# Block mixing gated recurrence, convolution and attention, then a product-key expert layer

A Trainium2 kernel in Tile, and a series of changes to it. Each change is traced through the code, then its result is given.

The kernel modulates its inputs, forms three mixing branches (gated recurrence, convolution, attention), projects their merged result and ends in a product-key expert layer. Most weights arrive through `wload`, which splits each into a high and a low part (`whi`, `wlo`), and `mm3` sums three matmuls of such parts in PSUM. The middle section runs `project`, `moments1`, `normalise`, `turn1`, `modulate` and `parts1` over four 128-row blocks in the order `BLOCKS = (1, 2, 3, 0)`, filling `thl`. The first expert products in `us` are formed from the columns of `thl` that blocks 1 to 3 fill and passed through a Gelu into `arun`. Tile pools own the SBUF and PSUM slots, and Tile derives the waits between engines and DMAs from the tile accesses.

## The inputs

The reference program's inputs, by name, type and shape:

~~~text
x: float32 [1, 512, 1024]
c: float32 [1, 1024]
ctx: float32 [1, 256, 1024]
c_ctx: float32 [1024]
w_ada: float32 [1, 1024, 6144]
b_ada: float32 [1, 6144]
w_in: float32 [1, 1024, 12288]
hg_lb_logits: float32 [1, 2, 1024]
hg_norm_g: float32 [1, 128]
w_hg_o: float32 [1, 1024, 1024]
conv_dw: float32 [1, 31, 1024]
conv_b: float32 [1, 1024]
conv_ln_g: float32 [1, 1024]
conv_ln_b: float32 [1, 1024]
w_conv_o: float32 [1, 1024, 1024]
att_qn_g: float32 [1, 128]
att_kn_g: float32 [1, 128]
w_att_o: float32 [1, 1024, 1024]
w_out: float32 [1, 1024, 1024]
ln1_g: float32 [1, 1024]
ln1_b: float32 [1, 1024]
peer_wq: float32 [1, 1024, 2048]
peer_k1: float32 [1, 128, 128]
peer_k2: float32 [1, 128, 128]
peer_u: float32 [1, 16384, 1024]
peer_v: float32 [1, 16384, 1024]
ln2_g: float32 [1, 1024]
ln2_b: float32 [1, 1024]
~~~

## The kernel

This version passes the check below. Parts that the changes do not touch are left out, as marked.

~~~python
from contextlib import ExitStack
from functools import partial
import numpy as np
import concourse.bass as bass
import concourse.tile as tile
from concourse import mybir
from concourse.masks import make_identity
F32 = mybir.dt.float32
F32R = mybir.dt.float32r
I32 = mybir.dt.int32
U32 = mybir.dt.uint32
U8 = mybir.dt.uint8
BF16 = mybir.dt.bfloat16
F16 = mybir.dt.float16
GS = 2.0 ** 15
AF = mybir.ActivationFunctionType
ALU = mybir.AluOpType
AX = mybir.AxisListType
PSUM = bass.MemoryType.PSUM
T, TC, D, KT = 512, 256, 1024, 8
NB, NBC = T // 128, TC // 128
H = 8
NCAND = 50
TOPK = 16
EPS = 1e-6
ALPHA = 2 ** 0.25
TINY = float(np.finfo(np.float32).tiny)
LEVELS = (1, 2, 4, 8, 16, 32, 64)
Z_Q, Z_FF, Z_FB, Z_I, Z_G, Z_CA, Z_CG, Z_AQ, Z_AK, Z_AV, Z_MG = 0, 8, 16, 24, 32, 40, 48, 56, 64, 68, 72
# ... lines 30 to 32 left out
    def cols(w, n):
        w = w.reshape(KT, 128, w.shape[-1] // n, n)
        return np.ascontiguousarray(w.transpose(2, 1, 0, 3))
    def part(v):
        return np.ascontiguousarray(v.reshape(-1, 128).T)
# ... lines 38 to 83 left out
def body(tc, I, O):
    nc = tc.nc
    V, A, P, G = nc.vector, nc.scalar, nc.tensor, nc.gpsimd
    def ap3(t, off, *dims):
        a = t[:]
        return bass.AP(tensor=a.tensor, offset=a.offset + off, ap=[list(a.ap[0])] + [list(d) for d in dims])
    def rowbc(src, n):
        return bass.AP(tensor=src.tensor, offset=src.offset, ap=[[0, 128], [1, n]])
    es = ExitStack()
    const = es.enter_context(tc.tile_pool(name="const", bufs=1))
    wes = ExitStack()
    wp = es.enter_context(tc.tile_pool(name="w", bufs=8))
    pms_ = ExitStack()
    pmm = pms_.enter_context(tc.tile_pool(name="pmm", bufs=3, space=PSUM))
    ident = const.tile([128, 128], F32, name="ident")
    make_identity(nc, ident)
    ones = const.tile([128, 1], F32, name="ones")
    V.memset(ones, 1.0)
    mhalf = const.tile([128, 8], F32, name="mhalf")
    V.memset(mhalf, -0.5)
    def wload(src, subs=(V, V), raw=None):
        raw = wp.tile([128, KT, 128], F32, name="wraw", bufs=3) if raw is None else raw
        if src is not None:
            nc.sync.dma_start(raw, src)
        his, los = [], []
        for i in range(2):
            r = raw[:, 4 * i:4 * i + 4, :]
            hi = wp.tile([128, 4, 128], F32R, name="whi")
            A.activation(hi, r, AF.Copy)
            lo = wp.tile([128, 4, 128], F32R, name="wlo")
            subs[i].tensor_sub(lo, r, hi.bitcast(F32))
            his.append(hi)
            los.append(lo)
        return his, los
    def split(hi, lo, src):
        A.activation(hi, src, AF.Copy)
        V.tensor_sub(lo, src, hi.bitcast(F32))
    def mm3(out, l, r, first, last):
        (lh, ll), (rh, rl) = l, r
        P.matmul(out, ll, rh, start=first, stop=False)
        P.matmul(out, lh, rl, start=False, stop=False)
        P.matmul(out, lh, rh, start=False, stop=last)
    def projT(out, w, x):
        for k in range(KT):
            mm3(out, [a[k // 4][:, k % 4, :] for a in w], [a[:, k, :] for a in x], k == 0, k == KT - 1)
    def pspow(out, ps, mul, tmp):
        V.tensor_scalar(tmp, ps, mul, EPS, op0=ALU.mult, op1=ALU.add)
        G.tensor_tensor(out, tmp, mhalf[:, :tmp.shape[-1]], op=ALU.pow)
    mod = const.tile([128, 48, 2], F32, name="mod")
    silc = const.tile([128, KT, 2], F32, name="silc")
    bada = const.tile([128, 48], F32, name="bada")
    cc = const.tile([128, KT, 2], F32, name="cc")
# ... lines 136 to 139 left out
    silp = const.tile([128, KT, 4], F32R, name="silp")
    V.tensor_copy(silp[:, :, 0:2], silc)
    V.tensor_sub(silp[:, :, 2:4], silc, silp[:, :, 0:2].bitcast(F32))
    comb = const.tile([128, 2], F32, name="comb")
    V.tensor_add(comb[:4, :], ident[:4, 0:2], ident[:4, 2:4])
    def ada_src(t, q_):
        return I['w_ada'][t, :, q_ * 2:q_ * 2 + 2, :].rearrange("p k (a e) -> p (k a) e", e=128)
    def ada(t, pool, row, rbufs, weights, fine=False):
        ps = pmm.tile([128, 512], F32, name="mm")
# ... lines 149 to 157 left out
        row = pool.tile([128, 512], F32, name=row, bufs=rbufs)
        V.tensor_copy(row[:4, :], ps[:4, :])
        yield
        pt = pmm.tile([128, 4, 2], F32, name="mm")
# ... lines 162 to 169 left out
    xp = es2.enter_context(tc.tile_pool(name="xp", bufs=1))
    xhl = [xp.tile([128, KT, T], F32R, name=n) for n in ("xh", "xl")]
    cxs = ExitStack()
    cx = cxs.enter_context(tc.tile_pool(name="cx", bufs=1))
    chl = [cx.tile([128, KT, TC], F32R, name=n) for n in ("ch", "cl")]
    css = ExitStack()
    cst = css.enter_context(tc.tile_pool(name="cst", bufs=1))
    masks = cst.tile([128, 7, 128], U8, name="masks")
    hgn = cst.tile([128, 1], F32, name="hgn")
    nc.scalar.dma_start(hgn, I['hg_g'])
    dw = cst.tile([128, KT, 31], F32, name="dw")
    nc.scalar.dma_start(dw, I['dw'])
    chan = {}
    for n in ('cb', 'clg', 'clb'):
        chan[n] = cst.tile([128, KT], F32, name=n)
        nc.scalar.dma_start(chan[n], I[n])
    hcs = ExitStack()
    hc = hcs.enter_context(tc.tile_pool(name="hc", bufs=1))
    og = hc.tile([128, H, T], F32, name="og")
    u = hc.tile([128, KT, T], F32, name="u")
    mx = ExitStack()
    mixp = mx.enter_context(tc.tile_pool(name="mixp", bufs=KT + 1, side="right"))
    usum = mixp.tile([128, T], F32, name="mix")
    mix = [mixp.tile([128, T], F32, name="mix") for _ in range(KT)]
    hs = ExitStack()
    hp = hs.enter_context(tc.tile_pool(name="hp", bufs=2))
    psc = hs.enter_context(tc.tile_pool(name="psc", bufs=2, space=PSUM))
    pms = hs.enter_context(tc.tile_pool(name="pms", bufs=3, space=PSUM))
    ET = mybir.EngineType
# ... lines 199 to 202 left out
    TABLE = {'hg': 'w_hg_o', 'conv': 'w_conv_o', 'att': 'w_att_o'}
    LOWS = {'in': (V, G), 'hg': (V, G), 'conv': (V, G), 'att': (V, V)}
    def source(kind, *i):
        if kind == 'ada':
            return I['w_adaT'][i[0]].rearrange("p (k e) -> p k e", e=128), None
        if kind == 'u':
            return I['uT'][i[0]].rearrange("p (k e) -> p k e", e=128), (V, G)
        return I[TABLE.get(kind, 'w_in')][i[0]], LOWS[kind]
    def want(*ws):
        for w in ws:
            todo.append(w)
    def run(*gens):
        for g in gens:
            for _ in g:
                pass
    loaded = []
    def preload():
        raw = wp.tile([128, KT, 128], F32, name="wraw", bufs=3)
        nc.sync.dma_start(raw, source(*todo[len(loaded)])[0])
        loaded.append(raw)
    def fetch_next(n=3):
        if todo and len(ready) < n:
            w = todo.pop(0)
            src, subs = source(*w)
            if w[0] == 'ada':
                raw = wp.tile([128, KT, 128], F32, name="wraw", bufs=3)
                nc.sync.dma_start(raw, src)
                ready.append((w, raw))
                return
            ready.append((w, wload(None, subs, loaded.pop(0)) if loaded else wload(src, subs)))
    def feed(*w):
        fetch_next(1)
        tag, t_ = ready.pop(0)
        assert tag == w, (tag, w)
        return t_
# ... lines 238 to 253 left out
    def fetch_raw(n):
        while queue and len(raws) < n:
            t, q_ = queue.pop(0)
            name = ("KS", "QP", "S", "KS", "QP", "S", "F")[(t * 4 + q_) % 7]
            raw = hp.tile([128, KT, 128], F32, name=name, bufs=1 if name == "F" else 2)
            nc.sync.dma_start(raw, ada_src(t, q_))
            raws.append(raw)
    def fetch_inputs(ks, *srcs):
        for src, dst, n in srcs:
            nc.sync.dma_start(dst[:, ks[0]:ks[-1] + 1, :n], I[src][:, ks[0]:ks[-1] + 1, :])
    def ada_weights(q_):
        fetch_raw(7)
        return wload(None, (V, V) if not queue and not raws[1:] else (V, G), raws.pop(0))
    def modulated(src, dst, hl, j, n, ks):
        for k in range(ks[0], ks[-1] + 2):
# ... lines 269 to 272 left out
            if k - 1 in ks:
                E = G if n == T and k in (4, 7) else V
# ... lines 275 to 277 left out
    def go(*gens):
        for g in gens:
            next(g, None)
    def chain(gens):
        for g in gens:
            yield from g
    def product(ps, w, x, step):
        for k in range(KT):
            mm3(ps, [a[k // 4][:, k % 4, :] for a in w], [a[:, k, :] for a in x], k == 0, k == KT - 1)
            if k % step == step - 1 and k < KT - 1:
                yield
# ... lines 289 to 291 left out
    SEG = ((xhl, NB, 2), (chl, NBC, 4))
    def inputs(h):
        w = feed('in', Z_I + h)
        parts = []
        for x, n, step in SEG:
            ps = pmm.tile([128, T], F32, name="mm")
            yield from product(ps[:, :n * 128], w, x, step)
            iT = hp.tile([128, T], F32, name="sg")
            A.activation(iT[:, :n * 128], ps[:, :n * 128], AF.Copy)
            parts.append((iT, n))
            yield
        hd[h].V = []
        for iT, n in parts:
            pt = pms.tile([128, n, 128], F32, name="ms")
            for b in range(n):
                P.transpose(pt[:, b, :], iT[:, b * 128:(b + 1) * 128], ident)
            v = hp.tile([128, n, 128], F32, name=f"V{n}", bufs=2 if n == NB else 1)
            A.activation(v, pt, AF.Copy)
            hd[h].V.append(v)
            yield
    def gates(ps, h, d, f, k, n):
        s = hp.tile([128, T], F32, name="sg")
        A.activation(s[:, :n], ps, AF.Sigmoid)
        A.activation(f, s[:, :n], AF.Identity, scale=omlb[:, d, h:h + 1], bias=lb[:, d, h:h + 1])
        V.tensor_scalar(f, f, TINY, None, op0=ALU.max)
        s = hp.tile([128, T], F32, name="sg")
        A.activation(s[:, :n], ps, AF.Sigmoid, scale=-1.0)
        A.activation(k, s[:, :n], AF.Copy, scale=omlb[:, d, h:h + 1])
    def direction(h, d):
        x_ = hd[h]
        if d == 0:
            x_.F = hp.tile([128, 2, T], F32, name="F", bufs=1)
            x_.KS = hp.tile([128, 2, T], F32, name="KS")
            x_.S = hp.tile([128, 2, NB, 128], F32, name="S")
        w = feed('in', (Z_FF, Z_FB)[d] + h)
        ps = pmm.tile([128, T], F32, name="mm")
        yield from product(ps[:, :TC], w, chl, 4)
        fc = hp.tile([128, TC], F32, name="fc", bufs=1)
        kc = hp.tile([128, TC], F32, name="kc", bufs=1)
        gates(ps[:, :TC], h, d, fc, kc, TC)
        sc = hp.tile([128, TC + 1], F32, name="scan", bufs=1)
        if d == 0:
            V.memset(sc[:, TC:TC + 1], 1.0)
            V.tensor_tensor_scan(ap3(sc, TC - 1, [-1, TC]), ap3(fc, TC - 1, [-1, TC]), ap3(fc, TC - 1, [-1, TC]),
                                 initial=1.0, op0=ALU.mult, op1=ALU.bypass)
            V.tensor_mul(kc, kc, sc[:, 1:])
        else:
            V.memset(sc[:, 0:1], 1.0)
            V.tensor_tensor_scan(sc[:, 1:], fc, fc, initial=1.0, op0=ALU.mult, op1=ALU.bypass)
            V.tensor_mul(kc, kc, sc[:, :TC])
        yield
        ps = pmm.tile([128, T], F32, name="mm")
        p_ = product(ps, w, xhl, 2)
        for _ in range(3):
            next(p_)
            yield
        next(p_, None)
        pt = pms.tile([128, NBC, 128], F32, name="ms")
        for b in range(NBC):
            P.transpose(pt[:, b, :], kc[:, b * 128:(b + 1) * 128], ident)
        kt = hp.tile([128, NBC, 128], F32, name="kct", bufs=1)
        A.activation(kt, pt, AF.Copy)
        yield
        yield from p_
        gates(ps, h, d, x_.F[:, d, :], x_.KS[:, d, :], T)
        yield
        ps = pms.tile([128, 128], F32, name="ms")
        for b in range(NBC):
            P.matmul(ps, kt[:, b, :], x_.V[1][:, b, :], start=b == 0, stop=b == NBC - 1)
        V.tensor_copy(x_.S[:, d, 0 if d == 0 else NB - 1, :], ps)
        yield
    def query(h):
        x_ = hd[h]
        w = feed('in', Z_Q + h)
        ps = pmm.tile([128, T], F32, name="mm")
        yield from product(ps, w, xhl, 2)
        s = hp.tile([128, T], F32, name="sg")
        A.activation(s, ps, AF.Sigmoid)
        x_.q = hp.tile([128, T], F32, name="q", bufs=1)
        V.tensor_mul(x_.q, ps, s)
        yield
        x_.KM = hp.tile([128, T], F32, name="KM")
        V.tensor_add(x_.KM, x_.KS[:, 0, :], x_.KS[:, 1, :])
        x_.QP = hp.tile([128, 2, T], F32, name="QP")
# ... lines 376 to 379 left out
    def diagonal(h):
        x_ = hd[h]
        x_.scT = hp.tile([128, NB, 128], F32, name="scT")
        ps = psc.tile([128, NB, 128], F32, name="sc")
        for b in range(NB):
            P.matmul(ps[:, b, :], x_.KM[:, b * 128:(b + 1) * 128], x_.q[:, b * 128:(b + 1) * 128], start=True, stop=True)
        A.activation(x_.scT, ps, AF.Copy)
    def keys_of(h, li):
        x_, w_ = hd[h], LEVELS[li]
        x_.KM = hp.tile([128, T], F32, name="KM")
        A.activation(x_.KM[:].rearrange("p (b x i) -> p b x i", x=2, i=w_),
                     ap3(x_.KS, 0, [2 * w_, T // w_ // 2], [T + w_, 2], [1, w_]), AF.Copy)
    def level(h, li):
        x_, w_ = hd[h], LEVELS[li]
        x_.ps = psc.tile([128, NB, 128], F32, name="sc")
        for b in range(NB):
            P.matmul(x_.ps[:, b, :], x_.KM[:, b * 128:(b + 1) * 128],
                     ap3(x_.QP, T + b * 128, [2 * w_, 64 // w_], [w_ - T, 2], [1, w_]), start=True, stop=True)
    def wider_keys(h, li):
        x_, w_ = hd[h], LEVELS[li]
        n = T // w_
        o = ap3(x_.KS, 0, [T + w_, 2], [2 * w_, n // 2], [1, w_])
        V.tensor_tensor(o, o, ap3(x_.tot, 1, [n - 1, 2], [2, n // 2], [0, w_]), op=ALU.mult)
    def wider_queries(h, li):
# ... lines 404 to 407 left out
        nt = hp.tile([128, 2, n // 2], F32, name=f"tot{w_}", bufs=1)
# ... lines 409 to 411 left out
    def states(h):
        x_ = hd[h]
        Vx = x_.V[0]
        KT_ = hp.tile([128, 6, 128], F32, name="KTt", bufs=1)
        for d in range(2):
            pt = pms.tile([128, 3, 128], F32, name="ms")
# ... lines 418 to 422 left out
        ps = [pms.tile([128, 3, 128], F32, name="ms") for _ in range(2)]
# ... lines 424 to 431 left out
        x_.oT = pms.tile([128, NB, 128], F32, name="ms")
# ... lines 433 to 436 left out
        sq = hp.tile([128, T], F32, name="sg")
        A.activation(sq, x_.oT, AF.Square)
        yield
        st = pms.tile([128, NB], F32, name="ms")
        for b in range(NB):
            P.matmul(st[:, b:b + 1], sq[:, b * 128:(b + 1) * 128], ones, start=True, stop=True)
        t1 = hp.tile([128, NB], F32, name="st1")
        rs = hp.tile([128, NB], F32, name="st2")
# ... lines 445 to 448 left out
        bc = pms.tile([128, NB, 128], F32, name="ms")
# ... lines 450 to 453 left out
    def out_gate(h):
        w = feed('in', Z_G + h)
        ps = pmm.tile([128, T], F32, name="mm")
        yield from product(ps, w, xhl, 2)
        s = hd[h].sg = hp.tile([128, T], F32, name="q", bufs=1)
        A.activation(s, ps, AF.Sigmoid)
        V.scalar_tensor_tensor(s, ps, hgn, s, op0=ALU.mult, op1=ALU.mult)
        yield
    def conv(j):
        ps = pmm.tile([128, T], F32, name="mm")
        yield from product(ps, feed('in', Z_CG + j), xhl, 2)
        s = hp.tile([128, T], F32, name="sg")
        A.activation(s, ps, AF.Sigmoid)
        yield
        ps = pmm.tile([128, T], F32, name="mm")
        yield from product(ps, feed('in', Z_CA + j), xhl, 2)
        up = hd[j].up = hp.tile([128, T + 30], F32, name="up", bufs=1)
# ... lines 471 to 486 left out
    def merge_gate(j):
        w = feed('in', Z_MG + j)
        ps = pmm.tile([128, T], F32, name="mm")
        yield from product(ps, w, xhl, 2)
        A.activation(mix[j], ps, AF.Sigmoid)
        yield
    def norm():
        bc = pms.tile([128, T], F32, name="ms")
        P.matmul(bc, ones[:, 0:1].to_broadcast([128, 128]), usum, start=True, stop=True)
        qsum = hp.tile([128, T], F32, name="scT")
        last = None
        for j in range(KT):
            uj = u[:, j, :]
            V.scalar_tensor_tensor(uj, bc, -1.0 / D, uj, op0=ALU.mult, op1=ALU.add)
            sq = hp.tile([128, T], F32, name="KM")
# ... lines 502 to 508 left out
        st = pms.tile([128, NB], F32, name="ms")
        for b in range(NB):
            P.matmul(st[:, b:b + 1], qsum[:, b * 128:(b + 1) * 128], ones, start=True, stop=True)
        t1 = const.tile([128, NB], F32, name="lt")
        rs = const.tile([128, NB], F32, name="lrs")
        pspow(rs, st, 1.0 / D, t1)
        yield
        uhl.extend([mp.tile([128, KT, T], F32R, name="uhi"), hc.tile([128, KT, T], F32R, name="og")])
        bc = pst.tile([128, NB, 128], F32, name="bc")
# ... lines 518 to 522 left out
        for j in range(KT):
# ... lines 524 to 526 left out
            s = mp.tile([128, T], F32, name="ms", bufs=2)
# ... lines 528 to 558 left out
    lbl = cst.tile([128, 2, H], F32, name="lbl")
    nc.scalar.dma_start(lbl, I['lbl'])
    levels = hp.tile([128, 128], F32, name="fc", bufs=1)
# ... lines 562 to 564 left out
    lbe = cst.tile([128, 2, H], F32, name="lbe")
# ... lines 566 to 585 left out
    lbp = cst.tile([128, 2, H], F32, name="lbp")
    V.reciprocal(lbp, lbe)
    V.tensor_mul(lbp, lbp, lbe)
    lb = cst.tile([128, 2, H], F32, name="lb")
    V.tensor_sub(lb, lbp, lbp)
    omlb = cst.tile([128, 2, H], F32, name="omlb")
# ... lines 592 to 642 left out
    mp = ms.enter_context(tc.tile_pool(name="mp", bufs=1))
    pst = ms.enter_context(tc.tile_pool(name="pst", bufs=2, space=PSUM))
    ohl = [mp.tile([128, KT, T], F32R, name=n) for n in ("ohi", "olo")]
# ... lines 646 to 648 left out
    for j in range(KT):
        ps = pmm.tile([128, T], F32, name="mm")
# ... lines 651 to 659 left out
    for j in range(KT):
        ps = pmm.tile([128, T], F32, name="mm")
# ... lines 662 to 665 left out
        s = mp.tile([128, T], F32, name="ms", bufs=2)
        A.activation(s, ps, AF.Sigmoid)
        ps = pmm.tile([128, T], F32, name="mm")
# ... lines 669 to 680 left out
    oat = oats.enter_context(tc.tile_pool(name="oat", bufs=1)).tile([128, H, T], F32, name="oat")
    ats = ExitStack()
    pmm = ats.enter_context(tc.tile_pool(name="pmm", bufs=2, space=PSUM))
    ap_ = ats.enter_context(tc.tile_pool(name="ap", bufs=2))
    pss = ats.enter_context(tc.tile_pool(name="pss", bufs=2, space=PSUM))
    ppt = ats.enter_context(tc.tile_pool(name="ppt", bufs=2, space=PSUM))
    cosT = ap_.tile([128, T], F32, name="cosT", bufs=1)
    sinT = ap_.tile([128, T], F32, name="sinT", bufs=1)
    swap = ap_.tile([128, 128], F32, name="swap", bufs=1)
    qng = ap_.tile([128, 2], F32, name="qng", bufs=1)
# ... lines 691 to 694 left out
    identr = ap_.tile([128, 128], F32R, name="identr", bufs=1)
    V.tensor_copy(identr, ident)
    SC = 128 ** -0.5
    def square(ps, n):
        sq = ap_.tile([128, T], F32, name="asq", bufs=3)
        A.activation(sq[:, :n * 128], ps[:, :n * 128], AF.Square)
        return sq
    def stat(*sqs):
        st = pmm.tile([128, 8], F32, name="mm")
# ... lines 704 to 708 left out
        t1 = ap_.tile([128, 8], F32, name="at", bufs=2)
        rs = ap_.tile([128, 8], F32, name="ars", bufs=5)
        pspow(rs[:, :i], st[:, :i], 1.0 / 128, t1[:, :i])
        return rs
    def rope(out, zg):
        rot = pmm.tile([128, T], F32, name="mm")
        P.matmul(rot, swap, zg, start=True, stop=True)
        r = ap_.tile([128, T], F32, name="asq", bufs=3)
        V.tensor_mul(r, rot, sinT)
        V.tensor_mul(out, zg, cosT)
        V.tensor_add(out, out, r)
    def bcast1(cols, n):
        bc = pmm.tile([128, NB, 128], F32, name="mm")
        for b in range(n):
            P.matmul(bc[:, b, :], cols[:, b:b + 1].to_broadcast([128, 128]), ident, start=True, stop=True)
        return bc[:].rearrange("p b t -> p (b t)")
    NS = NB + NBC
    steps = [a for j in range(32) for a in ((j,) if j % 4 < 3 else (j, None))]
    for g in range(3):
        for n, z in ((0, Z_AK + g + 1), (2, Z_AQ + 2 * g + 2), (3, Z_AV + g + 1), (2, Z_AQ + 2 * g + 3), (3, None)):
            want(*[('ada', a) for a in steps[:n] if a is not None])
            del steps[:n]
            if z is not None:
                want(('in', z))
    mg = [('in', Z_MG + 16 + j) for j in range(KT)]
    for n, m in ((2, 0), (3, 1), (3, 2), (2, 3)):
        want(*[('ada', a) for a in steps[:n] if a is not None])
        del steps[:n]
        want(*(mg[m:m + 1] if m < 3 else mg[3:]))
    want(*[('att', j) for j in range(KT)], ('u', 0), ('u', 1))
    kTs, Vas = {}, {}
    qT = [ap_.tile([128, T], F32R, name=n, bufs=1) for n in ("qh", "ql")]
    PT = [ap_.tile([128, NS, T], F32R, name=n, bufs=1) for n in ("PTh", "PTl")]
    SEG = ((xhl, NB, 0), (chl, NBC, NB))
    def key(g):
        kT = kTs[g] = [ap_.tile([128, T + TC], F32R, name=n) for n in ("kh", "kl")]
        w = feed('in', Z_AK + g)
        zs = []
        for x, n, o_ in SEG:
            ps = pmm.tile([128, T], F32, name="mm")
# ... lines 749 to 752 left out
            zg = ap_.tile([128, T], F32, name="zg", bufs=3)
            A.activation(zg[:, :n * 128], ps[:, :n * 128], AF.Copy, scale=qng[:, 1:2])
            zs.append((zg, square(ps, n)))
            yield
        rs = stat(*[(sq, n) for (x, n, o_), (zg, sq) in zip(SEG, zs)])
        yield
        for (x, n, o_), (zg, sq) in zip(SEG, zs):
            k_ = ap_.tile([128, T], F32, name="qT", bufs=2)[:, :n * 128]
            if n == NB:
                rope(k_, zg)
                V.tensor_mul(k_, k_, bcast1(rs[:, :NB], n))
            else:
                V.tensor_mul(k_, zg[:, :n * 128], bcast1(rs[:, NB:], n)[:, :n * 128])
            sl = slice(o_ * 128, (o_ + n) * 128)
            split(kT[0][:, sl], kT[1][:, sl], k_)
            yield
    def value(g):
        Va = Vas[g] = [ap_.tile([128, NS, 128], F32R, name=n) for n in ("vh", "vl")]
        w = feed('in', Z_AV + g)
        vs = []
        for x, n, o_ in SEG:
            ps = pmm.tile([128, T], F32, name="mm")
# ... lines 775 to 778 left out
            vT = ap_.tile([128, T], F32, name="zg", bufs=3)
# ... lines 780 to 782 left out
        for (x, n, o_), vT in zip(SEG, vs):
            pt = pmm.tile([128, NB, 128], F32, name="mm")
# ... lines 785 to 789 left out
    def query(h):
        w = feed('in', Z_AQ + h)
        ps = pmm.tile([128, T], F32, name="mm")
# ... lines 793 to 796 left out
        zg = ap_.tile([128, T], F32, name="zg", bufs=3)
# ... lines 798 to 800 left out
        qt = ap_.tile([128, T], F32, name="qT", bufs=2)
# ... lines 802 to 808 left out
    def begin(h):
        split(qT[0], qT[1], qs[h][1])
    pb, sb = {}, {}
    def scores(h, b):
        S = sb[b] = pss.tile([128, T + TC], F32, name="S")
        for sl in (slice(0, T), slice(T, T + TC)):
            mm3(S[:, sl], [t_[:, b * 128:(b + 1) * 128] for t_ in qT], [t_[:, sl] for t_ in kTs[h // 2]], True, True)
    def softmax(h, b):
        rs = qs[h][0]
        S = sb.pop(b)
        m = ap_.tile([128, 1], F32, name="smax")
        V.tensor_reduce(m, S, axis=AX.X, op=ALU.max)
        V.tensor_scalar(m, m, rs[:, b:b + 1], -1.0, op0=ALU.mult, op1=ALU.mult)
        p_ = ap_.tile([128, T + TC], F32, name="P")
        sm = ap_.tile([128, 1], F32, name="ssum")
        A.activation(p_, S, AF.Exp, scale=rs[:, b:b + 1], bias=m, accum_out=sm)
        pb[b] = p_, sm
    def norm(h, b):
        p_, sm = pb[b]
        V.reciprocal(sm, sm)
        V.tensor_scalar(p_, p_, sm, None, op0=ALU.mult)
    def turn(b):
        p_ = pb.pop(b)[0]
        for q_ in range(2):
            pt = ppt.tile([128, 3, 128], F32, name="pt")
# ... lines 834 to 838 left out
    def out(h):
        ps = pmm.tile([128, T], F32, name="mm")
        for s_ in range(NS):
            mm3(ps, [t_[:, s_, :] for t_ in Vas[h // 2]], [t_[:, s_, :] for t_ in PT], s_ == 0, s_ == NS - 1)
        A.activation(oat[:, h, :], ps, AF.Copy)
# ... lines 844 to 860 left out
    def do(f, *x):
        f(*x)
        yield
    silb = oat[:, 6:8, :].rearrange("p a t -> p (a t)")
    nc.scalar.dma_start(silb, rowbc(I['c_row'], D))
    for i in range(2):
        sgb = ap_.tile([128, T + TC], F32, name="P")[:, :T]
# ... lines 868 to 897 left out
    def mgate(j):
        w = feed('in', Z_MG + 16 + j)
        ps = pmm.tile([128, T], F32, name="mm")
# ... lines 901 to 904 left out
        s = ap_.tile([128, T], F32, name=("zg", "qT", "asq")[j % 3 if j < 6 else (0, 2)[j - 6]], bufs=(3, 2, 3)[j % 3 if j < 6 else (0, 2)[j - 6]])
# ... lines 906 to 909 left out
    for g in range(4):
        n = 8 * g
        if g == 3:
            slot(n, (qb,), (qb, a_, a_))
            m_ = chain([mgate(j) for j in range(KT)])
            for h in range(2):
                for i, nm in ((0, "kh"), (1, "kl")) if h == 0 else ((0, "vh"), (1, "vl")):
                    t_ = ap_.tile([128, T + TC] if h == 0 else [128, NS, 128], F32R, name=nm)
# ... lines 918 to 938 left out
    wo = [[xp.tile([128, KT, T], F32R, name=n) for n in ("xh", "xl")]]
    mh = [cx.tile([128, KT, TC], F32R, name=n) for n in ("ch", "cl")]
    mixhl = [[mh[k // 4][:, 2 * (k % 4):2 * (k % 4) + 2, :].rearrange("p a b -> p (a b)") for k in range(KT)],
             []]
    def mix_parts(j):
        mixhl[1].append(mixp.tile([128, T], F32R, name="mix"))
        split(mixhl[0][j], mixhl[1][j], mix[j])
    def wout(i):
        raw = wp.tile([128, KT, 128], F32, name="wraw", bufs=3)[:].rearrange("p (a b) e -> p a (b e)", a=2)
        k = 2 * (i % 4)
        nc.sync.dma_start(raw, I['w_out'][i // 4, :, k:k + 2, :])
        hi, lo = wo[i // 4]
        A.activation(hi[:, k:k + 2, :], raw, AF.Copy)
        for a, eng in ((0, V), (1, G)):
            eng.tensor_sub(lo[:, k + a, :], raw[:, a, :], hi[:, k + a, :].bitcast(F32))
# ... lines 954 to 956 left out
    PT = [ap_.tile([128, NS, T], F32R, name=n, bufs=1) for n in ("PTh", "PTl")]
# ... lines 958 to 961 left out
    for j in range(KT):
        if j % 2 == 0:
            wout(j // 2)
        w = feed('att', j)
        ps = pss.tile([128, T + TC], F32, name="S")[:, :T]
        for k in range(KT):
# ... lines 968 to 977 left out
    pmm = wes.enter_context(tc.tile_pool(name="pmm", bufs=3, space=PSUM))
    pus = ExitStack()
    PRE = 2
    pu = pus.enter_context(tc.tile_pool(name="pu", bufs=PRE, space=PSUM))
    ops = ExitStack()
    op = ops.enter_context(tc.tile_pool(name="op", bufs=2))
    x1 = op.tile([128, NB, D], F32, name="x1", bufs=1)
    ptr = ops.enter_context(tc.tile_pool(name="ptr", bufs=3, space=PSUM))
    x1d = tc.dram_tile([NB, 128, D], F32, name="x1d")
    lnc = op.tile([128, KT, 2], F32, name="lnc", bufs=1)
    g1 = op.tile([128, D], F32, name="g1", bufs=1)
    wo.append([op.tile([128, KT, T], F32R, name=n, bufs=1) for n in ("woh", "wol")])
    BLOCKS = (1, 2, 3, 0)
    nc.sync.dma_start(lnc, I['ln1c'])
    for b in BLOCKS:
        nc.sync.dma_start(x1[:, b, :], I['x'][b])
    for q_ in range(2):
        ps = pmm.tile([128, NB, 128], F32, name="mm")
        for i in range(4):
            P.matmul(ps[:, i, :], mod[:, 16 + q_ * 4 + i, 0:1].to_broadcast([128, 128]), ident, start=True, stop=True)
        A.activation(g1[:, q_ * 512:(q_ + 1) * 512], ps.rearrange("p a b -> p (a b)"), AF.Copy)
    gs = op.tile([128, KT], F32, name="gs", bufs=1)
    bs = op.tile([128, KT], F32, name="bs", bufs=1)
    V.tensor_scalar(mod[:, 32:40, 0], mod[:, 32:40, 0], 1.0, None, op0=ALU.add)
    V.tensor_mul(gs, lnc[:, :, 0], mod[:, 32:40, 0])
    V.tensor_mul(bs, lnc[:, :, 1], mod[:, 32:40, 0])
    V.tensor_add(bs, bs, mod[:, 24:32, 0])
    bst = {b: op.tile([128, 2, 6], F32, name=f"bst{b}", bufs=1) for b in BLOCKS}
    def project(h_, b):
        ps = pmm.tile([128, T], F32, name="mm")
        for k in range(KT):
            mm3(ps, [a[k][:, b * 128:(b + 1) * 128] for a in mixhl], [a[:, k, :] for a in wo[h_]], k == 0, k == KT - 1)
        t_ = op.tile([128, T], F32, name="t")
        sl = slice(h_ * 512, h_ * 512 + 512)
        V.tensor_mul(t_, ps, g1[:, sl])
        V.scalar_tensor_tensor(x1[:, b, sl], x1[:, b, sl], ALPHA, t_, op0=ALU.mult, op1=ALU.add)
        V.bn_stats(bst[b][:, h_, :], x1[:, b, sl])
    moms = {}
    def moments1(b):
        mv = op.tile([128, 2], F32, name="bmv")
        V.bn_aggr(mv, bst[b])
        V.tensor_scalar(mv[:, 0:1], mv[:, 0:1], -1.0, None, op0=ALU.mult)
        rs = moms[b] = op.tile([128, 2], F32, name="brs")
        pspow(rs[:, 0:1], mv[:, 1:2], 1.0, mv[:, 1:2])
        V.tensor_mul(rs[:, 1:2], rs[:, 0:1], mv[:, 0:1])
    def normalise(b):
        rs = moms[b]
        for i in range(2):
            xb = x1[:, b, i * 512:i * 512 + 512]
            A.activation(xb, xb, AF.Identity, scale=rs[:, 0:1], bias=rs[:, 1:2])
        nc.scalar.dma_start(x1d[b], x1[:, b, :])
    def turn1(b):
        xb = x1[:, b, :]
        pts = []
        for q_ in range(2):
            pt = ptr.tile([128, NB, 128], F32, name="pt")
            for i in range(4):
                j = q_ * 4 + i
                P.transpose(pt[:, i, :], xb[:, j * 128:(j + 1) * 128], ident)
            pts.append(pt)
        return pts
    def modulate(b, pts):
        tfs = []
        for q_, pt in enumerate(pts):
            tf = op.tile([128, 4, 128], F32, name="tf", bufs=4)
            for i in range(4):
                j = q_ * 4 + i
                if q_:
                    A.activation(tf[:, i, :], pt[:, i, :], AF.Identity, scale=gs[:, j:j + 1], bias=bs[:, j:j + 1])
                else:
                    V.tensor_scalar(tf[:, i, :], pt[:, i, :], gs[:, j:j + 1], bs[:, j:j + 1], op0=ALU.mult, op1=ALU.add)
            tfs.append(tf)
        return tfs
    def parts1(b, tfs):
        for q_, tf in enumerate(tfs):
            sl = (slice(None), slice(q_ * 4, q_ * 4 + 4), slice(b * 128, b * 128 + 128))
            split(thl[0][sl], thl[1][sl], tf)
    def turn_back(tfs):
        for q_, tf in enumerate(tfs):
            pt = ptr.tile([128, NB, 128], F32, name="pt")
            for i in range(4):
                P.transpose(pt[:, i, :], tf[:, i, :], ident)
            A.activation(ttok[:, q_ * 512:(q_ + 1) * 512], pt, AF.Copy)
    for i, b in enumerate(BLOCKS):
        wout(4 + i)
        project(0, b)
    thl = [xp.tile([128, KT, T], F32R, name=n) for n in ("xh", "xl")]
    for i, b in enumerate(BLOCKS[:3]):
        project(1, b)
        if i:
            pts = turn1(BLOCKS[i - 1])
        moments1(b)
        if i:
            tfs = modulate(BLOCKS[i - 1], pts)
        normalise(b)
        if i:
            parts1(BLOCKS[i - 1], tfs)
        fetch_next(4)
    project(1, 0)
    pts = turn1(3)
    moments1(0)
    tfs = modulate(3, pts)
    fetch_next(4)
    parts1(3, tfs)
    normalise(0)
    for _ in range(3):
        fetch_next(4)
    mx.close()
    x1p = es1.enter_context(tc.tile_pool(name="x1p", bufs=1, side="right"))
    ttok = x1p.tile([128, D], F32, name="ttok")
    us = [pu.tile([128, T], F32, name="pu")[:, :T - 128] for _ in range(PRE)]
    p_ = chain([product(us[i], feed('u', i), [t_[:, :, 128:] for t_ in thl], 4) for i in range(PRE)])
    go(p_)
    fetch_next(4)
    go(p_)
    pts = turn1(0)
    tfs = modulate(0, pts)
    UV = {}
    UV['q', 0] = wload(I['wq'][0], (V, G))
    parts1(0, tfs)
    run(p_)
    turn_back(tfs)
    UV['q', 1] = wload(I['wq'][1], (V, G))
    ops.close()
    cxs.close()
    NS_ = H * TOPK
    NT = 128
    TD = T - 128
    GT = 8
    GB = 24
    GN = 8
    RB = (3, 4)
    EARLY = 14
    NA = 32
    NU = 71
    AHEAD = (1, 2, 3, 3, 3, 3, 3, 1)
    thd = [t_[:, :, 128:] for t_ in thl]
    NEG = -3.0e38
    gap = es1.enter_context(tc.tile_pool(name="gap", bufs=1, side="right"))
    tks = ExitStack()
    tk = tks.enter_context(tc.tile_pool(name="tk", bufs=2))
    io8 = gap.tile([128, 128, GT], F16, name="io8")
    io1 = gap.tile([128, 128], F16, name="io1")
    arun = gap.tile([128, NA, TD], F32, name="gt")
    for i in range(PRE):
        A.activation(arun[:, i, :], us[i], AF.Gelu_apprx_tanh)
    pus.close()
    psk = tks.enter_context(tc.tile_pool(name="psk", bufs=4, space=PSUM))
    exf = tk.tile([128, NB, H, TOPK], F32, name="exf", bufs=1)
    gat = tk.tile([128, NB, H, TOPK], F32, name="gat", bufs=1)
    keys = tk.tile([128, 2, 128], F32, name="keys", bufs=1)
    nc.sync.dma_start(keys, I['k12T'])
    iraw = tk.tile([128, 128], F32, name="iraw", bufs=1)
    nc.sync.dma_start(iraw, I['iota'])
    iotaf = tk.tile([128, NCAND, TOPK], F32, name="eq", bufs=4)
    nc.sync.dma_start(iotaf, I['iotac'].rearrange("p (c k) -> p c k", k=TOPK))
    iotac = tk.tile([128, NCAND, TOPK], BF16, name="iotac", bufs=1)
    vrows = I['v'].rearrange("(a b) d -> a b d", b=128)
    def fetch(item):
        kind, i = item
        src = {'q': I['wq'], 'u': I['uT'], 'v': None}[kind]
        src = vrows[i] if kind == 'v' else src[i]
        if kind != 'q':
            src = src.rearrange("p (k e) -> p k e", e=128)
        UV[item] = wload(src, SUBS[kind])
    ad = tc.dram_tile([NU - NA, 128, TD], F32, name="ad")
    def keep(i2, ps):
        if i2 < NA:
            A.activation(arun[:, i2, :], ps, AF.Gelu_apprx_tanh)
        else:
            a_ = gap.tile([128, TD], F32, name="a", bufs=4)
            A.activation(a_, ps, AF.Gelu_apprx_tanh)
            nc.scalar.dma_start(ad[i2 - NA], a_)
    def activations(pool, name, i2):
        ps = pool.tile([128, TD], F32, name=name)
        projT(ps, UV.pop(('u', i2)), thd)
        keep(i2, ps)
    items = []
    for h in range(H):
        u0 = PRE + sum(AHEAD[:h])
        items += [('q', 2 * h), ('q', 2 * h + 1)] + [('u', u0 + i) for i in range(AHEAD[h])]
    items += [('u', i) for i in range(PRE + sum(AHEAD), NU)]
    SUBS = {'q': (G, G), 'u': (G, G)}
    pos = [2, 0]
    def ahead(n):
        while pos[0] < min(pos[1] + n, len(items)):
            fetch(items[pos[0]])
            pos[0] += 1
    late = []
    def next_item(pool, name):
        if pos[1] == len(items):
            return
        ahead(3)
        kind, i = items[pos[1]]
        pos[1] += 1
        if kind == 'u':
            activations(pool, name, i)
        else:
            ps = pool.tile([128, T], F32, name=name)
            projT(ps, UV.pop((kind, i)), thl)
            qT = tk.tile([128, T], F32, name="pq")
            A.activation(qT, ps, AF.Copy)
        while late:
            late.pop()()
        if kind == 'q':
            def scores():
                sc = psk.tile([128, NB, 128], F32, name="sk")
                for b in range(NB):
                    P.matmul(sc[:, b, :], qT[:, b * 128:(b + 1) * 128], keys[:, i % 2, :], start=True, stop=True)
                score[i] = sc
# ... lines 1188 to 1192 left out
    def equal(h, b, cf, pay):
        eb = tk.tile([128, NCAND, TOPK], BF16, name="eb", bufs=4)
        V.tensor_tensor(eb, iotac, cf[:, b:b + 1, :].to_broadcast([128, NCAND, TOPK]), op=ALU.is_equal)
        return h, b, eb, pay
    def pick(h, b, eb, pay):
        eq = tk.tile([128, NCAND, TOPK], F32, name="eq", bufs=4)
        G.tensor_tensor(eq, eb, pay[:, b, :, None].to_broadcast([128, NCAND, TOPK]), op=ALU.mult)
        return h, b, eq
    def total(h, b, eq):
        if b % 2:
            V.tensor_reduce(exf[:, b, h, :], eq[:].rearrange("p c k -> p k c"), axis=AX.X, op=ALU.add)
        else:
            for k in range(TOPK):
                ej = tk.tile([128, NCAND], F32, name="ej")
                A.activation(ej, eq[:, :, k], AF.Copy, accum_out=exf[:, b, h, k:k + 1])
    stage = [[], [], []]
    def decodes():
        new, stage[0] = stage[0][:2], stage[0][2:]
        for x in stage[2]:
            total(*x)
        stage[2] = [pick(*x) for x in stage[1]]
        stage[1] = [equal(*x) for x in new]
    def best(a_, i_, src, wk):
        R = range(NB)
# ... lines 1217 to 1226 left out
    def best_keys(h, s_, vv, ix):
        wk = tk.tile([128, NB, 128], F32, name="wk", bufs=1)
        best(vv[:, s_], ix[:, s_], score.pop(2 * h + s_), wk)
    next_item(pmm, "mm")
    for h in range(H):
        vv = tk.tile([128, 2, NB, TOPK], F32, name="vv")
        ii = tk.tile([128, 2, NB, TOPK], F32, name="ii")
        ix = tk.tile([128, 2, NB, TOPK], U32, name="ix")
# ... lines 1235 to 1243 left out
        cand = tk.tile([128, NB, NCAND], F32, name="cand")
        pay = tk.tile([128, NB, NCAND], F32, name="pay")
# ... lines 1246 to 1254 left out
        ci = tk.tile([128, NB, TOPK], U32, name="ci")
        best(top, ci, cand, cand)
        cf = tk.tile([128, NB, TOPK], BF16, name="cf")
        V.tensor_copy(cf, ci)
        stage[0] += [(h, b, cf, pay) for b in range(NB)]
    TR = [3, 3, 3, 3, 3]
# ... lines 1261 to 1265 left out
    sm = tk.tile([128, NB, H], F32, name="gsum", bufs=1)
# ... lines 1267 to 1278 left out
    idx0 = x1p.tile([128, NS_], I32, name="idx0")
    g0 = x1p.tile([128, NS_], F32, name="g0")
    islot = x1p.tile([128, TD, 2], F16, name="islot")
    jslot = x1p.tile([128, 1, TD], F16, name="jslot")
    gslot = x1p.tile([128, 2, TD], F16, name="gslot")
    ei = tk.tile([128, NB - 1, NS_], I32, name="ei", bufs=1)
    V.tensor_copy(ei, exf[:, 1:].rearrange("p b h k -> p b (h k)"))
    e2 = tk.tile([128, 2, NB - 1, NS_], I32, name="e2", bufs=1)
    V.tensor_scalar(e2[:, 0], ei, 7, None, op0=ALU.logical_shift_right)
    V.tensor_scalar(e2[:, 1], ei, 127, None, op0=ALU.bitwise_and)
    ef = tk.tile([128, 2, NB - 1, NS_], F32, name="ef", bufs=1)
    V.tensor_copy(ef, e2)
    for b in range(1, NB):
        pt = psk.tile([128, 3, 128], F32, name="sk")
# ... lines 1293 to 1298 left out
        gr = tk.tile([128, 128], F32, name="gr")
# ... lines 1300 to 1305 left out
    rp = es1.enter_context(tc.tile_pool(name="rp", bufs=1))
    rows = {}
    ysb = ttok
    act = rp.tile([128, NS_], F32, name="act", bufs=1)
    homes = [rp]
    ROWS = lambda: sum(RB[:len(homes)])
    def row(n):
        if n < 2 * NS_:
            i = int(len(homes) == 2 and n % sum(RB) >= RB[0])
            r = homes[i].tile([128, D], F32, name="raw", bufs=RB[i])
            G.indirect_dma_start(out=r, out_offset=None, in_=I['u'] if n < NS_ else I['v'],
                                 in_offset=bass.IndirectOffsetOnAxis(ap=idx0[:, n % NS_:n % NS_ + 1], axis=0))
            rows[n] = r
# ... lines 1319 to 1335 left out
    def order_rows():
        while gathered[2] < gathered[0] + ROWS() - 1:
            row(gathered[2])
            gathered[2] += 1
    ges = ExitStack()
    gp = ges.enter_context(tc.tile_pool(name="gp", bufs=2))
    pg = ges.enter_context(tc.tile_pool(name="pg", bufs=2, space=PSUM))
    gd = tc.dram_tile([128, TD // GB, NT, GB], F32, name="gd")
    steps = TD // GT
    def onehots(j):
        t1 = j * GT
        o1 = gp.tile([128, GT, NT], F16, name="o1")
# ... lines 1348 to 1351 left out
        o2 = gp.tile([128, NT, GT], F16, name="o2", bufs=1)
        V.tensor_tensor(o2, io8, jslot[:, :, t1:t1 + GT].to_broadcast([128, NT, GT]), op=ALU.is_equal)
        o3 = gp.tile([128, 2, NT, GT], F16, name="o3")
# ... lines 1355 to 1358 left out
    gates = {0: rp.tile([128, TD // GB, GN, GB], F32, name="gr")}
    def gate_products(j, o1, o3):
        t0 = j * GT % GB
        if t0 == 0:
            staged.append(gp.tile([128, NT, GB], F32, name="gs"))
        ps = pg.tile([128, GT, NT], F32, name="pg")
# ... lines 1365 to 1371 left out
    def parts():
        while pos[1] < len(items):
# ... lines 1374 to 1376 left out
            ps = pmm.tile([128, T], F32, name="mm")
# ... lines 1378 to 1386 left out
    RUN = 4 * (len(items) - pos[1] - 3)
# ... lines 1388 to 1398 left out
    pp = pes.enter_context(tc.tile_pool(name="pp", bufs=2))
    SUBS.update(u=(V, V), v=(V, V))
    def read_gates(n):
        g, i = n // GN + 1, n % GN
        if g < NT // GN and i < 5:
            if i == 0:
                gates[g] = (rp if g % 2 == 0 else pp).tile([128, TD // GB, GN, GB], F32, name="gr", bufs=1)
            sl = slice(TD // GB * i // 5, TD // GB * (i + 1) // 5)
            nc.sync.dma_start(gates[g][:, sl], gd[:, sl, g * GN:g * GN + GN, :])
    ph = {}
    def halves(i2, a_):
        names = ("raw", "raw") if i2 >= NT - 2 else ("ph", "pl")
        ph[i2] = [pp.tile([128, TD], F32R, name=n, bufs=RB[1] if n == "raw" else 2) for n in names]
        split(ph[i2][0], ph[i2][1], a_)
    def weigh(n, a_):
        v_ = a_.rearrange("p (b t) -> p b t", t=GB)
        V.tensor_tensor(v_, v_, gates[n // GN][:, :, n % GN, :], op=ALU.mult)
        halves(n, a_)
        if n % GN == GN - 1:
            del gates[n // GN]
        read_gates(n)
# ... lines 1420 to 1427 left out
    pacc = pes.enter_context(tc.tile_pool(name="pacc", bufs=1, space=PSUM))
    pa = pes.enter_context(tc.tile_pool(name="pa", bufs=2, space=PSUM))
    acc = [pacc.tile([128, 512], F32, name=f"acc{i}") for i in range(2 * (NB - 1))]
    LAST = 4
# ... lines 1432 to 1435 left out
    def shares(i):
        n = min(2 * NS_, EARLY + int(share * sum(budget[:i + 1])))
        out = [gather_step] * (n - gathered[1])
        gathered[1] = n
        return out
    todo = []
    def some(left):
        for f in [todo.pop(0) for _ in range(-(-len(todo) // left))]:
            f()
    def first(n, left):
        a_ = gap.tile([128, TD], F32, name="a", bufs=4)
        ps = pa.tile([128, TD], F32, name="pa")
# ... lines 1448 to 1454 left out
    def second(i, b, m):
        mm3(acc[2 * b + m], [t_[:, b * 128:(b + 1) * 128] for t_ in ph[i]],
            [t_[m].rearrange("p k e -> p (k e)") for t_ in UV['v', i]], i == 0, i == NT - 1)
    fin = []
    def prepare(k):
        if k == 0:
            t_ = gap.tile([128, NA, TD], F32, name="gt")[:].rearrange("p i t -> p (i t)")
# ... lines 1462 to 1464 left out
        elif k < 3:
            ps = pa.tile([128, 4, 128], F32, name="pa")
# ... lines 1467 to 1478 left out
    HALF = [slice(m * 512, m * 512 + 512) for m in range(2)]
    nst = {}
    def residual(b, m):
        if m == 0:
            nst[b] = pp.tile([128, 2, 6], F32, name="bst")
# ... lines 1484 to 1488 left out
    def moments(b):
        mv = pp.tile([128, 2], F32, name="bmv")
        V.bn_aggr(mv, nst[b])
        V.tensor_scalar(mv[:, 0:1], mv[:, 0:1], -1.0, None, op0=ALU.mult)
        rs = pp.tile([128, 2], F32, name="brs")
# ... lines 1494 to 1509 left out
    for i in range(NT - LAST):
# ... lines 1511 to 1517 left out
        else:
            if n + 1 == NU:
                fetch(('u', NU))
            if NA <= n + 1 < NU:
                back[n + 1] = gap.tile([128, TD], F32, name="a", bufs=4)
# ... lines 1523 to 1567 left out
def kernel(**inputs):
# ... lines 1569 to 1572 left out
    for name, a in host_layout(inputs).items():
        arrays[f"in_{name}_dram"] = a
        I[name] = nc.dram_tensor(f"in_{name}_dram", a.shape, mybir.dt.from_np(a.dtype), kind="ExternalInput").ap()
    out = nc.dram_tensor("out_0_dram", (NB, 128, D), F32, kind="ExternalOutput").ap()
# ... lines 1577 to 1581 left out
~~~

## The check

Each version is built for the chip and then run in the instruction-level simulator with its race detector on. The run must end, and the outputs must be finite and agree with the reference within bounds. A version can fail by a data race (a PSUM bank conflict among them), a semaphore race, a deadlock, NaN or inf, wrong values, a read of memory that it has not written, or a refusal by the build. The simulator fills memory that was never written with NaN and refuses most reads of bytes that still belong to an earlier tile. Tile gives a tile its slot at its first write; tiles of one tag take their slots in the order in which the code first writes them, while other ready work may be reordered; a deadlock over slots is found when the kernel is built.

## Change 1, to the kernel above

~~~diff
--- before.py
+++ after.py
@@ -1019,13 +1019,12 @@
         V.tensor_scalar(mv[:, 0:1], mv[:, 0:1], -1.0, None, op0=ALU.mult)
         rs = moms[b] = op.tile([128, 2], F32, name="brs")
         pspow(rs[:, 0:1], mv[:, 1:2], 1.0, mv[:, 1:2])
-        V.tensor_mul(rs[:, 1:2], rs[:, 0:1], mv[:, 0:1])
+        G.tensor_mul(rs[:, 1:2], rs[:, 0:1], mv[:, 0:1])
     def normalise(b):
+        xb = x1[:, b, :]
         rs = moms[b]
-        for i in range(2):
-            xb = x1[:, b, i * 512:i * 512 + 512]
-            A.activation(xb, xb, AF.Identity, scale=rs[:, 0:1], bias=rs[:, 1:2])
-        nc.scalar.dma_start(x1d[b], x1[:, b, :])
+        A.activation(xb, xb, AF.Identity, scale=rs[:, 0:1], bias=rs[:, 1:2])
+        nc.scalar.dma_start(x1d[b], xb)
     def turn1(b):
         xb = x1[:, b, :]
         pts = []
~~~

The change moves the product that fills `rs[:, 1:2]` in `moments1` from the vector engine to GpSimd, and `normalise` now scales a whole `x1` block with one activation instead of two. Two things are to be checked: whether `G.tensor_mul` reads finished values of `rs[:, 0:1]` and `mv[:, 0:1]`, and whether the `x1d[b]` store and `turn1` read `x1` only after the activation has written it.

`pspow(rs[:, 0:1], mv[:, 1:2], 1.0, mv[:, 1:2])` first runs `V.tensor_scalar` in place on `mv[:, 1:2]`, then `G.tensor_tensor` writes `rs[:, 0:1]`. The negation of `mv[:, 0:1]` is an earlier vector instruction. All operands of `G.tensor_mul` are [128, 1] columns of `op` tiles in SBUF, which GpSimd can reach. Tile sees both reads and makes the product wait for the pow and for the negation. Each Q7 core also reads only the 16 partitions of `rs` that it wrote, as the Trainium skill's GPSIMD reference assigns them. The operands are finished.

`xb = x1[:, b, :]` spans 1024 floats, exactly the old halves 0:512 and 512:1024, with the same per-partition scale and bias. The store reads this `xb`, so Tile holds it until the activation has written. `turn1(BLOCKS[i - 1])` runs one iteration after that block's `normalise`, `turn1(3)` follows the loop that normalised block 3, and `turn1(0)` follows `normalise(0)`. Both readers of the normalised `x1` therefore come after its writer.

Verdict: it passes the check.

Result: the version passed the check.

## Change 2, on top of change 1

~~~diff
--- before.py
+++ after.py
@@ -735,7 +735,7 @@
         want(*[('ada', a) for a in steps[:n] if a is not None])
         del steps[:n]
         want(*(mg[m:m + 1] if m < 3 else mg[3:]))
-    want(*[('att', j) for j in range(KT)], ('u', 0), ('u', 1))
+    want(*[('att', j) for j in range(KT)], ('u', 0))
     kTs, Vas = {}, {}
     qT = [ap_.tile([128, T], F32R, name=n, bufs=1) for n in ("qh", "ql")]
     PT = [ap_.tile([128, NS, T], F32R, name=n, bufs=1) for n in ("PTh", "PTl")]
@@ -1041,7 +1041,7 @@
             tf = op.tile([128, 4, 128], F32, name="tf", bufs=4)
             for i in range(4):
                 j = q_ * 4 + i
-                if q_:
+                if q_ or b == 3:
                     A.activation(tf[:, i, :], pt[:, i, :], AF.Identity, scale=gs[:, j:j + 1], bias=bs[:, j:j + 1])
                 else:
                     V.tensor_scalar(tf[:, i, :], pt[:, i, :], gs[:, j:j + 1], bs[:, j:j + 1], op0=ALU.mult, op1=ALU.add)
@@ -1084,17 +1084,16 @@
     mx.close()
     x1p = es1.enter_context(tc.tile_pool(name="x1p", bufs=1, side="right"))
     ttok = x1p.tile([128, D], F32, name="ttok")
-    us = [pu.tile([128, T], F32, name="pu")[:, :T - 128] for _ in range(PRE)]
-    p_ = chain([product(us[i], feed('u', i), [t_[:, :, 128:] for t_ in thl], 4) for i in range(PRE)])
-    go(p_)
-    fetch_next(4)
+    us = pu.tile([128, T], F32, name="pu")[:, :T - 128]
+    p_ = product(us, feed('u', 0), [t_[:, :, 128:] for t_ in thl], 4)
     go(p_)
     pts = turn1(0)
+    go(p_)
     tfs = modulate(0, pts)
+    parts1(0, tfs)
     UV = {}
     UV['q', 0] = wload(I['wq'][0], (V, G))
-    parts1(0, tfs)
-    run(p_)
+    fetch_next(4)
     turn_back(tfs)
     UV['q', 1] = wload(I['wq'][1], (V, G))
     ops.close()
@@ -1118,8 +1117,7 @@
     io8 = gap.tile([128, 128, GT], F16, name="io8")
     io1 = gap.tile([128, 128], F16, name="io1")
     arun = gap.tile([128, NA, TD], F32, name="gt")
-    for i in range(PRE):
-        A.activation(arun[:, i, :], us[i], AF.Gelu_apprx_tanh)
+    A.activation(arun[:, 0, :], us, AF.Gelu_apprx_tanh)
     pus.close()
     psk = tks.enter_context(tc.tile_pool(name="psk", bufs=4, space=PSUM))
     exf = tk.tile([128, NB, H, TOPK], F32, name="exf", bufs=1)
@@ -1153,9 +1151,9 @@
         keep(i2, ps)
     items = []
     for h in range(H):
-        u0 = PRE + sum(AHEAD[:h])
+        u0 = 1 + sum(AHEAD[:h])
         items += [('q', 2 * h), ('q', 2 * h + 1)] + [('u', u0 + i) for i in range(AHEAD[h])]
-    items += [('u', i) for i in range(PRE + sum(AHEAD), NU)]
+    items += [('u', i) for i in range(1 + sum(AHEAD), NU)]
     SUBS = {'q': (G, G), 'u': (G, G)}
     pos = [2, 0]
     def ahead(n):
~~~

The change computes one `u` product ahead instead of two, renumbers the later `u` items, modulates block 3 wholly on the scalar engine, and moves `parts1(0, tfs)` earlier. Two things are to be checked: whether `items` and `arun` cover every `u` index below `NU` exactly once, and whether two `go(p_)` calls issue all eight `k` steps of `us` before the Gelu reads it.

`AHEAD` sums to 19. With `u0 = 1 + sum(AHEAD[:h])` the eight heads list indices 1 to 19, and `range(1 + sum(AHEAD), NU)` adds 20 to 70. Index 0 is written by `A.activation(arun[:, 0, :], us, ...)`. `keep` places 1 to 31 in `arun` and 32 to 70 in the `NU - NA` = 39 entries of `ad`. Each index below 71 occurs once, and `('u', 0)`, now last in `want`, matches `feed('u', 0)`.

`product` yields where `k % step == step - 1 and k < KT - 1`; with step 4 and `KT` 8 that is only k = 3. The first `go(p_)` issues k = 0 to 3 and the second k = 4 to 7, both ahead of the Gelu. `us` has its own 2 KiB bank, so the transposes between the halves, which write `ptr` tiles, leave its sum alone. `parts1(0, tfs)` writes columns 0:128, while the product reads 128 onward. For block 3, ACT computes the same `gs` times input plus `bs`.

Verdict: it passes the check.

Result: the version passed the check.

## Change 3, on top of change 2

~~~diff
--- before.py
+++ after.py
@@ -312,11 +312,11 @@
     def gates(ps, h, d, f, k, n):
         s = hp.tile([128, T], F32, name="sg")
         A.activation(s[:, :n], ps, AF.Sigmoid)
-        A.activation(f, s[:, :n], AF.Identity, scale=omlb[:, d, h:h + 1], bias=lb[:, d, h:h + 1])
+        V.tensor_scalar(f, s[:, :n], omlb[:, d, h:h + 1], lb[:, d, h:h + 1], op0=ALU.mult, op1=ALU.add)
         V.tensor_scalar(f, f, TINY, None, op0=ALU.max)
         s = hp.tile([128, T], F32, name="sg")
         A.activation(s[:, :n], ps, AF.Sigmoid, scale=-1.0)
-        A.activation(k, s[:, :n], AF.Copy, scale=omlb[:, d, h:h + 1])
+        V.tensor_scalar(k, s[:, :n], omlb[:, d, h:h + 1], None, op0=ALU.mult)
     def direction(h, d):
         x_ = hd[h]
         if d == 0:
@@ -977,8 +977,7 @@
     oats.close()
     pmm = wes.enter_context(tc.tile_pool(name="pmm", bufs=3, space=PSUM))
     pus = ExitStack()
-    PRE = 2
-    pu = pus.enter_context(tc.tile_pool(name="pu", bufs=PRE, space=PSUM))
+    pu = pus.enter_context(tc.tile_pool(name="pu", bufs=1, space=PSUM))
     ops = ExitStack()
     op = ops.enter_context(tc.tile_pool(name="op", bufs=2))
     x1 = op.tile([128, NB, D], F32, name="x1", bufs=1)
~~~

The change computes `f` and `k` in `gates` with vector `tensor_scalar` instructions instead of scalar activations, removes `PRE`, and gives the `pu` pool one buffer. Two things are to be checked: whether the new instructions apply `omlb` and `lb` with the same arithmetic and operand order as the activations, and whether one `pu` slot serves every tile taken from that pool, with no use of `PRE` left.

The replaced activation computes scale times input plus bias, with `omlb[:, d, h:h + 1]` as scale and `lb[:, d, h:h + 1]` as bias. The new `V.tensor_scalar` takes `s[:, :n]`, multiplies by the first scalar and adds the second, in that order. Both scalars are [128, 1] F32, which meets the rule on the Trainium skill's page "VectorE: DVE Perf Modes" that two pointer scalars of one vector instruction share a dtype. For `k` the second scalar is `None`, leaving the bare product of the old Copy. `s` is in SBUF; the two Sigmoids still read `ps`. In `gates` each `sg` tile still has one reader, now on the vector engine, and that reader writes the same `f` or `k` as before, so the two slots keep turning.

`us = pu.tile([128, T], F32, name="pu")[:, :T - 128]` is the single tile taken from `pu`: 512 floats, one bank. It is filled by one product, read by one Gelu, and `pus.close()` follows. `pmm`, `pu` and `ptr` hold 3 + 1 + 3 = 7 of 8 banks. In the printed lines of the version it starts from, `PRE` stands only in its definition and in `bufs=PRE`; both are deleted.

Verdict: it passes the check.

Result: the version passed the check.

## Change 4, on top of change 1

~~~diff
--- before.py
+++ after.py
@@ -1041,7 +1041,7 @@
             tf = op.tile([128, 4, 128], F32, name="tf", bufs=4)
             for i in range(4):
                 j = q_ * 4 + i
-                if q_:
+                if q_ or b == 3:
                     A.activation(tf[:, i, :], pt[:, i, :], AF.Identity, scale=gs[:, j:j + 1], bias=bs[:, j:j + 1])
                 else:
                     V.tensor_scalar(tf[:, i, :], pt[:, i, :], gs[:, j:j + 1], bs[:, j:j + 1], op0=ALU.mult, op1=ALU.add)
@@ -1057,44 +1057,53 @@
             for i in range(4):
                 P.transpose(pt[:, i, :], tf[:, i, :], ident)
             A.activation(ttok[:, q_ * 512:(q_ + 1) * 512], pt, AF.Copy)
-    for i, b in enumerate(BLOCKS):
-        wout(4 + i)
-        project(0, b)
     thl = [xp.tile([128, KT, T], F32R, name=n) for n in ("xh", "xl")]
-    for i, b in enumerate(BLOCKS[:3]):
-        project(1, b)
-        if i:
-            pts = turn1(BLOCKS[i - 1])
-        moments1(b)
-        if i:
-            tfs = modulate(BLOCKS[i - 1], pts)
-        normalise(b)
-        if i:
-            parts1(BLOCKS[i - 1], tfs)
-        fetch_next(4)
+    def finish(b, pts):
+        parts1(b, modulate(b, pts))
+    wout(4)
+    project(0, 1)
+    wout(5)
+    wout(6)
+    project(0, 2)
+    wout(7)
+    project(1, 1)
+    moments1(1)
+    normalise(1)
+    project(1, 2)
+    pts = turn1(1)
+    moments1(2)
+    finish(1, pts)
+    normalise(2)
+    fetch_next(4)
+    project(0, 3)
+    project(1, 3)
+    pts = turn1(2)
+    moments1(3)
+    finish(2, pts)
+    normalise(3)
+    fetch_next(4)
+    project(0, 0)
+    pts = turn1(3)
     project(1, 0)
-    pts = turn1(3)
+    finish(3, pts)
     moments1(0)
-    tfs = modulate(3, pts)
+    normalise(0)
     fetch_next(4)
-    parts1(3, tfs)
-    normalise(0)
-    for _ in range(3):
-        fetch_next(4)
     mx.close()
     x1p = es1.enter_context(tc.tile_pool(name="x1p", bufs=1, side="right"))
     ttok = x1p.tile([128, D], F32, name="ttok")
     us = [pu.tile([128, T], F32, name="pu")[:, :T - 128] for _ in range(PRE)]
-    p_ = chain([product(us[i], feed('u', i), [t_[:, :, 128:] for t_ in thl], 4) for i in range(PRE)])
-    go(p_)
+    p_ = [product(us[i], feed('u', i), [t_[:, :, 128:] for t_ in thl], 4) for i in range(PRE)]
+    go(p_[0])
     fetch_next(4)
-    go(p_)
+    go(p_[0])
+    go(p_[1])
     pts = turn1(0)
+    go(p_[1])
     tfs = modulate(0, pts)
+    parts1(0, tfs)
     UV = {}
     UV['q', 0] = wload(I['wq'][0], (V, G))
-    parts1(0, tfs)
-    run(p_)
     turn_back(tfs)
     UV['q', 1] = wload(I['wq'][1], (V, G))
     ops.close()
~~~

The change interleaves the `project` calls of both halves with the finishing of each block, creates `thl` before them, splits the `u` products into two generators, and modulates block 3 on the scalar engine. Two things are to be checked: whether every `project(0, b)` can read `wo[0]` before `thl` takes the `xh` and `xl` slots, and whether both generators in `p_` finish before the Gelu reads `us`.

`wo[0]` and `thl` are both tiles of the tags `xh` and `xl` in `xp`, which has `bufs=1`. `project(0, b)` reads `wo[0]` for b = 1, 2, 3 and 0. `thl` asks for its slot at its first write, the `A.activation(hi, src, AF.Copy)` inside `finish(1, pts)`. Only `project(0, 1)` and `project(0, 2)` stand before that write.

The copy waits on ACT for the one `xh` slot. ScalarE's queue is strict FIFO by the Trainium skill's PSUM page, so `normalise(2)`, written after the copy, waits behind it wherever Tile keeps the order of the code. On PE, where the same page keeps matmuls in program order, `turn1(2)` needs block 2 normalised, and `project(0, 0)` stands behind `turn1(2)` wherever Tile keeps the order of the code. Without `project(0, 0)`, `wo[0]` keeps the slot, which closes the circle. Later `wload` calls also need ACT for `hi`, so three raw tiles fill `wraw` and a fourth load waits.

Each generator in `p_` yields once, at k = 3, and gets two `go` calls ahead of the Gelu, so that place is sound. The build is already stuck on the slots.

Verdict: it deadlocks.

Result: the version deadlocked.

~~~text
DeadlockException: Deadlock detected!
Tile wraw_10162 (needed by I-10163, InstDMACopy from kernel.py::107) is waiting for a slot of tag 'wraw' (without tag= or offset=, a tile's tag is its name) of pool 'w' (bufs=3); all of that tag's slots are held by wraw_10059, wraw_10081, wraw_10122.
Tile xh_9618 (needed by I-9792, InstActivation from kernel.py::119) is waiting for a slot of tag 'xh' (without tag= or offset=, a tile's tag is its name) of pool 'xp' (bufs=1); all of that tag's slots are held by xh_9198.
If the tiles on a line above must be live at the same time, raise bufs= for their tag or give some of them another tag.
  line 1585, in kernel: with tile.TileContext(nc) as tc:
~~~

## Change 5, on top of change 1

~~~diff
--- before.py
+++ after.py
@@ -1041,7 +1041,7 @@
             tf = op.tile([128, 4, 128], F32, name="tf", bufs=4)
             for i in range(4):
                 j = q_ * 4 + i
-                if q_:
+                if q_ or b == 3:
                     A.activation(tf[:, i, :], pt[:, i, :], AF.Identity, scale=gs[:, j:j + 1], bias=bs[:, j:j + 1])
                 else:
                     V.tensor_scalar(tf[:, i, :], pt[:, i, :], gs[:, j:j + 1], bs[:, j:j + 1], op0=ALU.mult, op1=ALU.add)
@@ -1085,16 +1085,17 @@
     x1p = es1.enter_context(tc.tile_pool(name="x1p", bufs=1, side="right"))
     ttok = x1p.tile([128, D], F32, name="ttok")
     us = [pu.tile([128, T], F32, name="pu")[:, :T - 128] for _ in range(PRE)]
-    p_ = chain([product(us[i], feed('u', i), [t_[:, :, 128:] for t_ in thl], 4) for i in range(PRE)])
-    go(p_)
+    p_ = [product(us[i], feed('u', i), [t_[:, :, 128:] for t_ in thl], 4) for i in range(PRE)]
+    go(p_[0])
     fetch_next(4)
-    go(p_)
+    go(p_[0])
+    go(p_[1])
     pts = turn1(0)
+    go(p_[1])
     tfs = modulate(0, pts)
+    parts1(0, tfs)
     UV = {}
     UV['q', 0] = wload(I['wq'][0], (V, G))
-    parts1(0, tfs)
-    run(p_)
     turn_back(tfs)
     UV['q', 1] = wload(I['wq'][1], (V, G))
     ops.close()
~~~

The change modulates block 3 wholly on the scalar engine, replaces the chained `u` products with two separately stepped generators, and issues `parts1(0, tfs)` before the `wq` load. Two things are to be checked: whether the `go` calls issue every `k` step of both products in `p_`, and whether `parts1(0, tfs)` writes only `thl` columns that the products do not read.

`product` yields only where `k % step == step - 1 and k < KT - 1`, which with step 4 and `KT` 8 means k = 3. `p_[0]` gets two `go` calls and so does `p_[1]`; each pair issues k = 0 to 3, then k = 4 to 7, and `next(g, None)` absorbs the end. The two `feed` calls run while the list is built, in the order of `want`. The two `us` tiles take the two `pu` slots, one 2 KiB bank each, so the `start` of one sum cannot clear the other, and `turn1(0)` writes `ptr` tiles. All sixteen steps are issued before the Gelu.

`parts1(0, tfs)` writes `slice(b * 128, b * 128 + 128)` with b = 0, columns 0:128 of `thl`. The products read `t_[:, :, 128:]`, filled by blocks 1 to 3, so the two sets are disjoint. Two `u` weights and two `wq` weights need 8 `whi` slots of 8. For block 3, the activation forms the same `gs` times input plus `bs` as the vector instruction.

Verdict: it passes the check.

Result: the version passed the check.
